# A change to a kernel

A Trainium2 kernel in Tile. Each change is traced through the code before it is run; then its result is given, and at the end why.

## The inputs

From the reference program:

~~~python
D_MODEL = 2048
BATCH = 1
SEQ = 256
DEPTH = 1
N_META = 16
N_BRANCH = 4
BRANCH_WIDTH = D_MODEL // 4
LRU_WIDTH = BRANCH_WIDTH
LRU_HEADS = 4
LRU_BLOCK = LRU_WIDTH // LRU_HEADS
LRU_CONV = 4
LRU_C = 8.0
POOL_WINDOWS = (2, 4, 8, 16)
POOL_WIDTH = BRANCH_WIDTH
POOL_GROUP = POOL_WIDTH // len(POOL_WINDOWS)
HGRN_HEADS = 4
HGRN_KDIM = 128
HGRN_VDIM = BRANCH_WIDTH // HGRN_HEADS
HGRN_KWIDTH = HGRN_HEADS * HGRN_KDIM
HGRN_VWIDTH = HGRN_HEADS * HGRN_VDIM
HGRN_CHUNK = 64
DIFF_HEADS = 4
DIFF_HEAD_DIM = 64
DIFF_VDIM = 2 * DIFF_HEAD_DIM
DIFF_QK_WIDTH = DIFF_HEADS * 2 * DIFF_HEAD_DIM
DIFF_V_WIDTH = DIFF_HEADS * DIFF_VDIM
ATTN_BLOCK = 128
REL_BUCKETS = 32
REL_MAX_DIST = 128
FFN_HIDDEN = ((8 * D_MODEL // 3 + 255) // 256) * 256
SPLIT_WIDTHS = (LRU_WIDTH, LRU_WIDTH, POOL_WIDTH, HGRN_KWIDTH, HGRN_KWIDTH, HGRN_VWIDTH, HGRN_VWIDTH, DIFF_QK_WIDTH, DIFF_QK_WIDTH, DIFF_V_WIDTH, N_BRANCH * D_MODEL)
N_IN = sum(SPLIT_WIDTHS)
_first_inputs = setup_inputs
~~~

The reference program's inputs, by name, type and shape:

~~~text
x: float32 [1, 256, 2048]
meta_tokens: float32 [16, 2048]
rel_bias: float32 [32, 4]
hgrn_lower_bounds: float32 [1, 512]
norm_mix_pre: float32 [1, 2048]
norm_mix_post: float32 [1, 2048]
norm_ffn_pre: float32 [1, 2048]
norm_ffn_post: float32 [1, 2048]
w_in: float32 [1, 2048, 13312]
lru_conv_w: float32 [1, 4, 512]
lru_conv_b: float32 [1, 512]
lru_w_a: float32 [1, 4, 128, 128]
lru_b_a: float32 [1, 512]
lru_w_x: float32 [1, 4, 128, 128]
lru_b_x: float32 [1, 512]
lru_lambda: float32 [1, 512]
pool_w: float32 [1, 4, 128, 128]
pool_scale: float32 [1, 512]
hgrn_norm: float32 [1, 128]
diff_lambda: float32 [1, 4, 64]
diff_subln: float32 [1, 128]
w_branch: float32 [1, 4, 512, 2048]
w_out: float32 [1, 2048, 2048]
ffn_w_gu: float32 [1, 2048, 11264]
ffn_w_down: float32 [1, 5632, 2048]
~~~

## The kernel

This version passes the check below.

~~~python
import math
from contextlib import ExitStack, contextmanager
import numpy as np
import concourse.bass as bass
import concourse.tile as tile
from concourse import mybir
from concourse._compat import with_exitstack
F32 = mybir.dt.float32
F32R = mybir.dt.float32r
U32 = mybir.dt.uint32
AF = mybir.ActivationFunctionType
ALU = mybir.AluOpType
AX = mybir.AxisListType
P = 128
D = 2048
KC = D // P
NM = 16
NS = 256
T = NM + NS
H = 4
FF = 5632
NB = FF // 512
EPS = 1e-6
LAMBDA_INIT = 0.8 - 0.6 * math.exp(-0.3 * 0)
NEG = -1.0e30
LEVELS = (64, 32, 16, 8, 4, 2, 1)
NR = 400
N_WARM = 10
RSTD_AT = 4
N_WARM2 = 10
LAG = 2
ZW = H * T
C_NMIX, C_NFFN, C_CW, C_CB, C_BA, C_BX, C_LAM, C_PSC, C_LB, C_HN, C_SUB = (
    0, 16, 32, 48, 52, 56, 60, 64, 68, 72, 73)
NPRM = 74
K_ID, K_REV, K_MASK = 0, 128, 256
NCST = 256 + 64 * len(LEVELS)
LRU_X, LRU_G, POOL_U, HQ, HF, HI, HOG, DQ, DK, DV = range(10)
class Weights:
    def __init__(self, nc, pools, units, pairs):
        self.nc, self.units = nc, units
        self.raw, self.spl = pools
        self.ahead = 4
        self.order = [(i, h) for i in range(len(units)) for h in range(2)]
        for i in pairs:
            self.order[2 * i:2 * i + 4] = [(i, 0), (i + 1, 0), (i, 1), (i + 1, 1)]
        self.at = {x: n for n, x in enumerate(self.order)}
        self.loaded, self.parts = {}, {}
        self.loaded_to = self.split_to = 0
    def load(self, upto):
        while self.loaded_to < min(upto, len(self.units)):
            i = self.loaded_to
            t = self.loaded[i] = self.raw.tile([P, 2048], F32, tag="raw", name=f"raw{i}")
            w = 512 if i == 2 else 2048
            for c in range(0, 2048, w):
                self.nc.sync.dma_start(out=t[:, c:c + w], in_=self.units[i][:, c:c + w])
            self.loaded_to += 1
    def steps(self):
        i, h = self.order[self.split_to]
        self.split_to += 1
        self.load(i + 1)
        n = 2 if i < 3 else 1
        w = 1024 // n
        hi = self.spl.tile([P, 1024], F32R, tag="wh", name=f"wh{i}_{h}")
        lo = self.spl.tile([P, 1024], F32R, tag="wl", name=f"wl{i}_{h}")
        self.parts[i, h] = hi, lo
        for q in range(n):
            s = slice(q * w, (q + 1) * w)
            r = self.loaded[i][:, h * 1024 + q * w: h * 1024 + (q + 1) * w]
            self.last_hi = self.nc.scalar.activation(hi[:, s], r, AF.Copy)
            e = self.nc.gpsimd if i == 0 else self.nc.vector
            self.last_lo = e.tensor_tensor(lo[:, s], r, hi[:, s].bitcast(F32), op=ALU.subtract)
            yield
    def split(self, upto):
        while self.split_to < min(upto, len(self.order)):
            for _ in self.steps():
                pass
    def get(self, i):
        self.load(i + 4)
        self.split(max(self.at[i, 0], self.at[i, 1]) + 1 + self.ahead)
        return self.parts.pop((i, 0)), self.parts.pop((i, 1))
@with_exitstack
def hybrid_block(ctx: ExitStack, tc: tile.TileContext, xT, xtok, prm, cst, lw, dlam, relb, onehot,
                 wpost, w_in, w_g, w_br, w_out, w_gu, w_dn, out):
    nc = tc.nc
    cp = ctx.enter_context(tc.tile_pool(name="cp", bufs=1))
    xp = ctx.enter_context(tc.tile_pool(name="xp", bufs=1))
    rawp = ctx.enter_context(tc.tile_pool(name="rawp", bufs=3))
    splp = ctx.enter_context(tc.tile_pool(name="splp", bufs=5))
    zp = ctx.enter_context(tc.tile_pool(name="zp", bufs=17))
    gp = ctx.enter_context(tc.tile_pool(name="gp", bufs=6))
    tp = ctx.enter_context(tc.tile_pool(name="tp", bufs=2))
    pm = ctx.enter_context(tc.tile_pool(name="pm", bufs=4, space=bass.MemoryType.PSUM))
    px = ctx.enter_context(tc.tile_pool(name="px", bufs=4, space=bass.MemoryType.PSUM))
    dp = ctx.enter_context(tc.tile_pool(name="dp", bufs=1, space=bass.MemoryType.DRAM))
    V, S, G, PE = nc.vector, nc.scalar, nc.gpsimd, nc.tensor
    def z(name, shape=(P, ZW), dtype=F32):
        return zp.tile(list(shape), dtype, tag="z", name=name)
    def g4(name, shape=(P, 1024), dtype=F32):
        return gp.tile(list(shape), dtype, tag="g", name=name)
    def t4(name, shape=(P, 1024), dtype=F32):
        return tp.tile(list(shape), dtype, tag="t", name=name)
    def mm(name, shape=(P, 512)):
        return pm.tile(list(shape), F32, tag="mm", name=name)
    def mx(name, shape=(P, 512)):
        return px.tile(list(shape), F32, tag="mx", name=name)
    def small(name, shape, dtype=F32):
        return cp.tile(list(shape), dtype, tag=name, name=name)
    units = [w_in[p * 4 + b] for p in (HF, HQ, HI, HOG, DQ, DK, DV, LRU_X, LRU_G, POOL_U) for b in range(4)]
    n_branch = len(units)
    STASH = 6
    gate_order = [(n, k) for n in range(4) for k in range(4)]
    sched = [("gate", x) for x in gate_order[:STASH]]
    for n in range(4):
        sched.append(("proj", n))
        sched += [("gate", x) for x in gate_order[STASH + 4 * n:STASH + 4 * n + 4]]
    for kind, x in sched:
        if kind == "gate":
            i = 4 * (4 * x[1] + x[0])
            units += [w_g[i + g] for g in range(4)]
        else:
            units += [w_br[4 * k + x] for k in range(4)]
    u_out = len(units)
    units += [w_out[i] for i in range(16)]
    u_gu = len(units)
    for j in range(NB):
        units += [w_gu[4 * i + g] for i in (j, NB + j) for g in range(4)]
    u_dn = len(units)
    units += [w_dn[i] for i in range(44)]
    W = Weights(nc, (rawp, splp), units, (0,))
    prm_t = small("prm", [P, NPRM])
    nc.sync.dma_start(out=prm_t, in_=prm)
    def col(c, n=1):
        return prm_t[:, c:c + n]
    ones = small("ones", [P, P])
    G.memset(ones, 1.0)
    c_mh = small("c_mh", [P, 1])
    G.memset(c_mh, -0.5)
    tbl = small("tbl", [P, 1])
    S.activation(tbl, ones[:, :1], AF.Sqrt)
    warm = mx("warm")
    for i in range(N_WARM):
        PE.matmul(warm[:, :P], lhsT=ones, rhs=ones, start=True, stop=True)
    def rsqrt(out_, var, shape):
        G.tensor_tensor(out_, var, c_mh.broadcast_to(list(shape)), op=ALU.pow)
    xs = xp.tile([P, 2, KC, T], F32R, tag="xs", name="xs")
    xh, xl = xs[:, 0], xs[:, 1]
    xr = []
    raw = [rawp.tile([P, 2048], F32, tag="raw", name=f"raw{i}") for i in range(2)]
    for i in range(4):
        t = z(f"xr{i}", (P, 4, T))
        w = 2 if i == 0 else 4
        for j in range(0, 4, w):
            nc.sync.dma_start(out=t[:, j:j + w, :], in_=xT[:, 4 * i + j:4 * i + j + w, :])
            if j == 0:
                for k in range(2):
                    nc.sync.dma_start(out=raw[k][:, 512 * i:512 * i + 512], in_=units[k][:, 512 * i:512 * i + 512])
        xr.append(t)
    for k in range(2):
        W.loaded[k] = raw[k]
    W.loaded_to = 2
    W.load(3)
    cst_t = small("cst", [P, NCST])
    nc.sync.dma_start(out=cst_t, in_=cst)
    ident = cst_t[:, K_ID:K_ID + P]
    rev = cst_t[:, K_REV:K_REV + P]
    first = [W.steps() for _ in range(4)]
    for kc in range(KC):
        if kc % 4 == 0:
            for g in first[kc // 8 * 2:kc // 8 * 2 + 2]:
                next(g)
        r = xr[kc // 4][:, kc % 4, :]
        x_act = S.activation(xh[:, kc, :], r, AF.Copy, scale=col(C_NMIX + kc))
        x_dve = V.scalar_tensor_tensor(xl[:, kc, :], r, col(C_NMIX + kc), xh[:, kc, :].bitcast(F32),
                                       op0=ALU.mult, op1=ALU.subtract)
    for g in first:
        for _ in g:
            pass
    W.split(5)
    x_done = x_act, x_dve, W.last_hi, W.last_lo
    rstd = small("rstd", [P, T])
    rhalf = small("rhalf", [P, 2])
    sq = [z(f"xsq{i}", (P, 4, T)) for i in range(4)]
    for i in range(2):
        G.tensor_tensor(sq[i], xr[i], xr[i], op=ALU.mult)
    def make_rstd():
        for i in range(2, 4):
            S.activation(sq[i], xr[i], AF.Square)
        yield
        V.tensor_tensor(sq[0], sq[0], sq[1], op=ALU.add)
        V.tensor_tensor(sq[2], sq[2], sq[3], op=ALU.add)
        yield
        V.tensor_tensor(sq[0], sq[0], sq[2], op=ALU.add)
        V.tensor_tensor(sq[0][:, 0:2, :], sq[0][:, 0:2, :], sq[0][:, 2:4, :], op=ALU.add)
        V.tensor_tensor(sq[0][:, 0, :], sq[0][:, 0, :], sq[0][:, 1, :], op=ALU.add)
        yield
        yield
        yield
        ps = mx("ps_ssq")
        PE.matmul(ps[:, :T], lhsT=ones, rhs=sq[0][:, 0, :], start=True, stop=True)
        for t in range(2):
            PE.matmul(ps[:, T + t:T + t + 1], lhsT=sq[0][:, 0, NM + t * P:NM + (t + 1) * P], rhs=ones[:, :1], start=True, stop=True)
        V.tensor_scalar(out=rstd, in0=ps[:, :T], scalar1=1.0 / D, scalar2=EPS, op0=ALU.mult, op1=ALU.add)
        r0, r1 = sq[1][:, 0, :], sq[1][:, 1, :]
        S.activation(r0, rstd, AF.Sqrt)
        V.reciprocal(r0, r0)
        V.tensor_tensor(r1, r0, r0, op=ALU.mult)
        V.scalar_tensor_tensor(r1, r1, -0.5, rstd, op0=ALU.mult, op1=ALU.mult)
        V.scalar_tensor_tensor(rstd, r1, 1.5, r0, op0=ALU.add, op1=ALU.mult)
        V.tensor_scalar(out=rhalf, in0=ps[:, T:T + 2], scalar1=1.0 / D, scalar2=EPS, op0=ALU.mult, op1=ALU.add)
        rsqrt(rhalf, rhalf, (P, 2))
        V.tensor_scalar_mul(rhalf, rhalf, 0.5)
    def passes(ps, hi, l, c, v, kc, n_kc=KC):
        a, b = hi[:, c * P:(c + 1) * P], l[:, c * P:(c + 1) * P]
        first, last = kc == 0, kc == n_kc - 1
        if len(ps.shape) == 2:
            PE.matmul(ps, lhsT=a, rhs=v[:, 0, :], start=first, stop=False)
            PE.matmul(ps, lhsT=a, rhs=v[:, 1, :], start=False, stop=False)
            PE.matmul(ps, lhsT=b, rhs=v[:, 0, :], start=False, stop=last)
        elif last:
            PE.matmul(ps[:, 1, :], lhsT=b, rhs=v[:, 0, :], start=False, stop=False)
            PE.matmul(ps, lhsT=a, rhs=v, start=False, stop=True)
        else:
            PE.matmul(ps, lhsT=a, rhs=v, start=first, stop=False)
            PE.matmul(ps[:, 1, :], lhsT=b, rhs=v[:, 0, :], start=False, stop=False)
    def blocks(us, ps_aps, ranges):
        parts = [W.get(u) for u in us]
        for h in range(2):
            for c in range(8):
                kc = 8 * h + c
                for pt, ps_ap, (lo, n) in zip(parts, ps_aps, ranges):
                    passes(ps_ap, *pt[h], c, xs[:, :, kc, lo:lo + n], kc)
            if h == 0:
                mixers.tick()
    def block(ps_ap, u, lo, n):
        blocks([u], [ps_ap], [(lo, n)])
    def two(t):
        return t.rearrange("p (a n) -> p a n", a=2)
    def split_to(hi, lo, src, scale=None):
        if scale is None:
            i = S.activation(hi, src, AF.Copy)
            V.tensor_tensor(lo, src, hi.bitcast(F32), op=ALU.subtract)
        else:
            i = S.activation(hi, src, AF.Copy, scale=scale)
            V.scalar_tensor_tensor(lo, src, scale, hi.bitcast(F32), op0=ALU.mult, op1=ALU.subtract)
        return i
    zt = {}
    yt = {}
    def alloc_y(k):
        yt[k] = [z(f"y{k}_{i}", (P, 2, 2, NS), F32R) for i in range(2)]
    def put_y(k, src, scale=None, tok=slice(None)):
        for i, y in enumerate(yt[k]):
            split_to(y[:, 0, :, tok], y[:, 1, :, tok], src[:, 2 * i:2 * i + 2, :], scale)
    def R4(t):
        return t.rearrange("p (h t) -> p h t", h=H)
    def mixer_c():
        yield 1
        lbt = small("lbt", [P, 28])
        e0, lb, la_, l1b, omb = (lbt[:, 4 * i:4 * i + 4] for i in range(5))
        V.tensor_tensor(e0, col(C_LB, 4), col(C_LB, 4), op=ALU.subtract)
        S.activation(e0, e0, AF.Exp)
        yield
        V.reciprocal(lb, e0)
        V.tensor_tensor(lb, lb, e0, op=ALU.mult)
        V.tensor_tensor(lb, lb, lb, op=ALU.subtract)
        t5 = lbt[:, 20:24]
        V.tensor_scalar(out=t5, in0=lb, scalar1=0.0, scalar2=NEG, op0=ALU.is_equal, op1=ALU.mult)
        V.tensor_scalar_max(la_, lb, 1e-37)
        V.tensor_scalar(out=omb, in0=lb, scalar1=-1.0, scalar2=1.0, op0=ALU.mult, op1=ALU.add)
        yield 4
        f = zt[HF]
        m = z("c_m", (P, H, T))
        V.scalar_tensor_tensor(m, f, -1.0, f, op0=ALU.mult, op1=ALU.max)
        yield
        S.activation(m, m, AF.Exp, scale=-1.0)
        S.activation(m, m, AF.Ln, bias=1.0)
        S.activation(la_, la_, AF.Ln)
        S.activation(l1b, omb, AF.Ln)
        yield
        yield
        ls = z("c_ls", (P, H, T))
        V.tensor_tensor(la_, la_, t5, op=ALU.add)
        V.scalar_tensor_tensor(ls, f, 0.0, m, op0=ALU.min, op1=ALU.subtract)
        yield
        def bc(v):
            return v.unsqueeze(2).broadcast_to([P, H, T])
        k, dd = f, m
        V.tensor_tensor(k, ls, f, op=ALU.subtract)
        G.tensor_tensor(ls, ls, bc(l1b), op=ALU.add)
        yield
        S.activation(k, k, AF.Exp)
        G.tensor_tensor(dd, ls, bc(la_), op=ALU.subtract)
        yield
        V.scalar_tensor_tensor(dd, dd, -1.0, dd, op0=ALU.mult, op1=ALU.max)
        G.tensor_tensor(k, k, bc(omb), op=ALU.mult)
        yield
        S.activation(dd, dd, AF.Exp, scale=-1.0)
        V.tensor_tensor(ls, ls, bc(la_), op=ALU.max)
        S.activation(dd, dd, AF.Ln, bias=1.0)
        msk = z("c_msk", (P, H, T))
        G.memset(msk, 1.0)
        for t0 in (0, NM, NM + P):
            G.memset(msk[:, :, t0:t0 + 1], 0.0)
        yield
        yield
        V.tensor_tensor(ls, ls, dd, op=ALU.add)
        yield
        b = z("c_b", (P, H, T))
        flat = lambda t: t.rearrange("p h t -> p (h t)")
        V.tensor_tensor_scan(flat(b), flat(msk), flat(ls), 0.0, op0=ALU.mult, op1=ALU.add)
        yield 8
        q = zt[HQ]
        kR, bR, kA, bA = k[:, :, NM:], b[:, :, NM:], k[:, :, :NM], b[:, :, :NM]
        acc = z("c_acc", (P, 8, P))
        psd = [mx(f"psd{i}", (P, 4, P)) for i in range(2)]
        for i in range(8):
            h, c = i // 2, i % 2
            PE.matmul(psd[i // 4][:, i % 4, :], lhsT=kR[:, h, c * P:(c + 1) * P],
                      rhs=q[:, h, c * P:(c + 1) * P], start=True, stop=True)
        def halves(t, w):
            v = t.rearrange("p h (n a w) -> p h n a w", a=2, w=w)
            return v[:, :, :, 0, :], v[:, :, :, 1, :]
        def level_exp(w):
            e = z(f"c_e{w}", (P, H, NS))
            el, er = halves(e, w)
            bl, br = halves(bR, w)
            ref = bl[:, :, :, w - 1:w].broadcast_to([P, H, P // w, w])
            V.tensor_tensor(el, ref, bl, op=ALU.subtract)
            V.tensor_tensor(er, br, ref, op=ALU.subtract)
            S.activation(e, e, AF.Exp)
            return e
        def level_mul(e, w):
            el, er = halves(e, w)
            V.tensor_tensor(el, el, halves(kR, w)[0], op=ALU.mult)
            V.tensor_tensor(er, er, halves(q, w)[1], op=ALU.mult)
        def level_mm(e, w):
            ps = mx(f"psl{w}", (P, 8, 64 // w, w))
            e8 = e.rearrange("p h (c t) -> p (h c) t", c=2)
            for i in range(8):
                PE.matmul(ps[:, i], lhsT=e8[:, i, :], rhs=e8[:, i, :].rearrange("p (n a w) -> p n a w", a=2, w=w)[:, :, 1, :],
                          start=True, stop=True)
            return ps
        def level_put(ps, li, w):
            mk = cst_t[:, K_MASK + 64 * li:K_MASK + 64 * li + 64].bitcast(U32)
            mk = mk.rearrange("p (n w) -> p n w", w=w).unsqueeze(1).broadcast_to([P, 8, 64 // w, w])
            V.copy_predicated(acc.rearrange("p i (n a w) -> p i n a w", a=2, w=w)[:, :, :, 1, :], mk, ps)
        es, pss = {}, {}
        n = len(LEVELS)
        for i in range(n + 3):
            if i == 1:
                for j in range(2):
                    V.tensor_tensor(acc[:, 4 * j:4 * j + 4, :], psd[j], ident.unsqueeze(1).broadcast_to([P, 4, P]), op=ALU.mult)
            if 3 <= i:
                level_put(pss.pop(i - 3), i - 3, LEVELS[i - 3])
            if 2 <= i < n + 2:
                pss[i - 2] = level_mm(es.pop(i - 2), LEVELS[i - 2])
            yield
            if 1 <= i < n + 1:
                level_mul(es[i - 1], LEVELS[i - 1])
            if i < n:
                yield
                es[i] = level_exp(LEVELS[i])
            yield
        qe = z("c_qe", (P, H, NS))
        S.activation(qe, bR, AF.Exp)
        kb = z("c_kb", (P, 768))
        ke, ka, ka2 = R4(kb[:, :512]), R4(kb[:, 512:576]), R4(kb[:, 576:640])
        eb = kb[:, 640:644]
        bl4 = bR[:, :, P - 1:P]
        V.tensor_tensor(ke, bl4.broadcast_to([P, H, P]), bR[:, :, :P], op=ALU.subtract)
        V.tensor_tensor(ka, bA[:, :, NM - 1:NM].broadcast_to([P, H, NM]), bA, op=ALU.subtract)
        V.tensor_copy(eb.unsqueeze(2), bl4)
        yield
        G.tensor_tensor(qe, qe, q, op=ALU.mult)
        S.activation(kb[:, :576], kb[:, :576], AF.Exp)
        S.activation(eb, eb, AF.Exp)
        yield
        V.tensor_tensor(ke, ke, kR[:, :, :P], op=ALU.mult)
        G.tensor_tensor(ka, ka, kA, op=ALU.mult)
        G.tensor_tensor(ka2, ka, eb.unsqueeze(2).broadcast_to([P, H, NM]), op=ALU.mult)
        yield
        yield
        xa = z("c_xa", (P, 1024))
        psa = [mx(f"psa{i}", (NM, 2, NS)) for i in range(2)]
        for h in range(H):
            PE.matmul(psa[h // 2][:, h % 2, :P], lhsT=ka[:, h, :], rhs=qe[:, h, :P], start=True, stop=True)
            PE.matmul(psa[h // 2][:, h % 2, P:], lhsT=ka2[:, h, :], rhs=qe[:, h, P:], start=True, stop=True)
        yield
        for i in range(2):
            V.tensor_copy(xa[:NM, 512 * i:512 * i + 512], psa[i].rearrange("p h t -> p (h t)"))
        xa4 = R4(xa[:NM])
        xb = z("c_xb", (P, 1024))
        psb = mx("psb", (P, H, P))
        for h in range(H):
            PE.matmul(psb[:, h, :], lhsT=ke[:, h, :], rhs=qe[:, h, P:], start=True, stop=True)
        yield
        V.tensor_copy(xb[:, :512], psb.rearrange("p h t -> p (h t)"))
        xb4 = R4(xb[:, :512])
        yield 12
        v = zt[HI]
        pv = mx("pvA", (NM, H, P))
        for h in range(H):
            PE.transpose(out=pv[:, h, :], in_=v[:, h, :NM], identity=ident)
        yield
        V.tensor_copy(xb[:NM, 512:1024], pv.rearrange("p h t -> p (h t)"))
        va = R4(xb[:NM, 512:1024])
        vt = z("c_vt", (P, 2, H, P))
        for c in range(2):
            pv = mx(f"pv{c}", (P, H, P))
            for h in range(H):
                PE.transpose(out=pv[:, h, :], in_=v[:, h, NM + c * P:NM + (c + 1) * P], identity=ident)
            yield
            V.tensor_copy(vt[:, c], pv)
        yield
        on = z("c_on", (P, 2, H, P))
        st = small("c_st", [P, 16])
        po = []
        for c in range(2):
            ps = mx(f"po{c}", (P, H, P))
            for h in range(H):
                PE.matmul(ps[:, h, :], lhsT=acc[:, 2 * h + c, :], rhs=vt[:, c, h, :], start=True, stop=False)
                if c:
                    PE.matmul(ps[:, h, :], lhsT=xb4[:, h, :], rhs=vt[:, 0, h, :], start=False, stop=False)
                PE.matmul(ps[:, h, :], lhsT=xa4[:, h, c * P:(c + 1) * P], rhs=va[:, h, :], start=False, stop=True)
            yield
            S.activation(on[:, c], ps, AF.Square)
            po.append(ps)
        yield
        V.tensor_reduce(out=st[:, 0:8], in_=on.rearrange("p c h v -> p (c h) v"), axis=AX.X, op=ALU.add)
        V.tensor_scalar(out=st[:, 8:16], in0=st[:, 0:8], scalar1=1.0 / P, scalar2=EPS, op0=ALU.mult, op1=ALU.add)
        rsqrt(st[:, 8:16], st[:, 8:16], (P, 8))
        yield
        for c in range(2):
            V.tensor_tensor(on[:, c], po[c], st[:, 8 + 4 * c:12 + 4 * c].unsqueeze(2).broadcast_to([P, H, P]), op=ALU.mult)
        yield 16
        og = zt[HOG]
        th = z("c_th", (P, H, NS))
        S.activation(th, og, AF.Tanh, scale=0.5)
        hw = small("hw", [P, 1])
        V.tensor_scalar_mul(hw, col(C_HN), 0.5)
        yield
        V.scalar_tensor_tensor(th, th, 1.0, og, op0=ALU.add, op1=ALU.mult)
        for c in range(2):
            pt = mx(f"pt{c}", (P, H, P))
            for h in range(H):
                PE.transpose(out=pt[:, h, :], in_=on[:, c, h, :], identity=ident)
            yield
            sl = th[:, :, c * P:(c + 1) * P]
            V.scalar_tensor_tensor(sl, pt, hw, sl, op0=ALU.mult, op1=ALU.mult)
        yield
        alloc_y(2)
        put_y(2, th)
        yield
    lamt = small("lamt", [P, 4])
    def mixer_d():
        yield 12
        rb = small("rb", [32, H])
        nc.gpsimd.dma_start(out=rb, in_=relb)
        oh = z("d_oh", (32, T))
        nc.gpsimd.dma_start(out=oh, in_=onehot)
        dl = z("d_dl", (P, 256))
        nc.gpsimd.dma_start(out=dl, in_=bass.AP(tensor=dlam.tensor, offset=dlam.offset, ap=[[0, P], [1, 256]]))
        rr = z("d_rr", (H, NR))
        G.memset(rr, NEG)
        yield 16
        pr = mx("d_pr")
        PE.matmul(pr[:H, :T], lhsT=rb, rhs=oh, start=True, stop=True)
        d4 = dl.rearrange("p (i d) -> p i d", i=4)
        V.tensor_tensor(d4[:, 0, :], d4[:, 0, :], d4[:, 1, :], op=ALU.mult)
        V.tensor_tensor(d4[:, 1, :], d4[:, 2, :], d4[:, 3, :], op=ALU.mult)
        V.tensor_reduce(out=lamt[:, 0:2], in_=d4[:, 0:2, :], axis=AX.X, op=ALU.add)
        yield
        V.tensor_copy(rr[:, :T], pr[:H, :T])
        rd = dp.tile([H, NR], F32, tag="rd", name="rd")
        nc.gpsimd.dma_start(out=rd, in_=rr)
        S.activation(lamt[:, 0:2], lamt[:, 0:2], AF.Exp)
        yield
        V.tensor_tensor(lamt[:, 2:3], lamt[:, 1:2], lamt[:, 0:1], op=ALU.subtract)
        V.tensor_scalar_add(lamt[:, 2:3], lamt[:, 2:3], -LAMBDA_INIT)
        bias = []
        for c, (off, n) in enumerate(((128, NM + P), (0, T))):
            bt = z(f"d_bias{c}", (P, H, n))
            nc.gpsimd.dma_start(out=bt, in_=bass.AP(tensor=rd.tensor, offset=rd.offset + off, ap=[[1, P], [NR, H], [1, n]]))
            bias.append(bt)
        yield 24
        q, k = zt[DQ], zt[DK]
        st = small("d_st", [P, 48])
        od = z("d_on", (P, 2, H, P))
        vt = None
        lgs = {}
        def logits(c, n):
            lg = lgs[c] = [z(f"d_lg{c}{i}", (P, H, n)) for i in range(2)]
            todo = []
            for h in range(H):
                for m in range(2):
                    ps = mx(f"d_ps{c}{h}{m}")
                    pr_ = slice(64 * m, 64 * m + 64)
                    PE.matmul(ps[:, :n], lhsT=q[pr_, h, c * P:(c + 1) * P], rhs=k[pr_, h, :n], start=True, stop=True)
                    todo.append((m, h, ps))
                yield
                for m, h_, ps in todo:
                    V.tensor_tensor_reduce(out=lg[m][:, h_, :], in0=ps[:, :n], in1=bias[c][:, h_, :], scale=1.0, scalar=-3e38,
                                           op0=ALU.add, op1=ALU.max, accum_out=st[:, 4 * m + h_:4 * m + h_ + 1])
                todo = []
            V.tensor_scalar_mul(st[:, 8:16], st[:, 0:8], -1.0)
            yield
            for m in range(2):
                for h in range(H):
                    i = 4 * m + h
                    S.activation(lg[m][:, h, :], lg[m][:, h, :], AF.Exp, bias=st[:, 8 + i:9 + i],
                                 accum_out=st[:, 16 + i:17 + i])
                yield
            V.reciprocal(st[:, 24:32], st[:, 16:24])
            V.tensor_scalar(out=st[:, 28:32], in0=st[:, 28:32], scalar1=lamt[:, 2:3], scalar2=None, op0=ALU.mult)
            r0 = st[:, 24:28].unsqueeze(2).broadcast_to([P, H, n])
            G.tensor_tensor(lg[0], lg[0], r0, op=ALU.mult)
            yield
            for h in range(H):
                V.scalar_tensor_tensor(lg[0][:, h, :], lg[1][:, h, :], st[:, 28 + h:29 + h], lg[0][:, h, :],
                                       op0=ALU.mult, op1=ALU.add)
            yield
        for c, n in enumerate((NM + P, T)):
            yield from logits(c, n)
            if vt is None:
                yield 28
                v = zt[DV]
                va = z("d_va", (NM, H, P))
                pv = mx("d_pvA", (NM, H, P))
                for h in range(H):
                    PE.transpose(out=pv[:, h, :], in_=v[:, h, :NM], identity=ident)
                yield
                V.tensor_copy(va, pv)
                vt = z("d_vt", (P, 2, H, P))
                for cc in range(2):
                    pv = mx(f"d_pv{cc}", (P, H, P))
                    for h in range(H):
                        PE.transpose(out=pv[:, h, :], in_=v[:, h, NM + cc * P:NM + (cc + 1) * P], identity=ident)
                    yield
                    V.tensor_copy(vt[:, cc], pv)
            lg = lgs.pop(c)
            wt = z(f"d_wt{c}", (P, c + 1, H, P))
            wa = z(f"d_wa{c}", (NM, H, P))
            pw = mx(f"d_pwA{c}", (NM, H, P))
            for h in range(H):
                PE.transpose(out=pw[:, h, :], in_=lg[0][:, h, :NM], identity=rev)
            yield
            V.tensor_copy(wa, pw)
            for cc in range(c + 1):
                pw = mx(f"d_pw{c}{cc}", (P, H, P))
                for h in range(H):
                    PE.transpose(out=pw[:, h, :], in_=lg[0][:, h, NM + cc * P:NM + (cc + 1) * P], identity=rev)
                yield
                V.tensor_copy(wt[:, cc], pw)
            yield
            ps = mx(f"d_po{c}", (P, H, P))
            for h in range(H):
                PE.matmul(ps[:, h, :], lhsT=wa[:, h, :], rhs=va[:, h, :], start=True, stop=False)
                for cc in range(c + 1):
                    PE.matmul(ps[:, h, :], lhsT=wt[:, cc, h, :], rhs=vt[:, cc, h, :], start=False, stop=cc == c)
            yield
            S.activation(od[:, c], ps, AF.Square)
            yield
            V.tensor_reduce(out=st[:, 32 + 4 * c:36 + 4 * c], in_=od[:, c], axis=AX.X, op=ALU.add)
            rs = st[:, 40 + 4 * c:44 + 4 * c]
            V.tensor_scalar(out=rs, in0=st[:, 32 + 4 * c:36 + 4 * c], scalar1=1.0 / P, scalar2=EPS, op0=ALU.mult, op1=ALU.add)
            rsqrt(rs, rs, (P, 4))
            yield
            V.tensor_tensor(od[:, c], ps, rs.unsqueeze(2).broadcast_to([P, H, P]), op=ALU.mult)
            yield
        alloc_y(3)
        sw = small("sw", [P, 1])
        V.tensor_scalar_mul(sw, col(C_SUB), 1.0 - LAMBDA_INIT)
        for c in range(2):
            pt = mx(f"d_pt{c}", (P, H, P))
            for h in range(H):
                PE.transpose(out=pt[:, h, :], in_=od[:, c, h, :], identity=ident)
            yield
            sl = slice(c * P, (c + 1) * P)
            put_y(3, pt, sw, sl)
    def mixer_a():
        yield 24
        a = small("a_sp", [P, 32])
        e, s, s2, po, sp, m8, p8, hb = (a[:, 4 * i:4 * i + 4] for i in range(8))
        lam = col(C_LAM, 4)
        V.scalar_tensor_tensor(e, lam, -1.0, lam, op0=ALU.mult, op1=ALU.max)
        V.tensor_scalar_min(e, e, 87.0)
        yield
        S.activation(e, e, AF.Exp, scale=-1.0)
        yield
        V.tensor_scalar_add(s, e, 2.0)
        V.reciprocal(s, s)
        V.tensor_tensor(s, s, e, op=ALU.mult)
        V.tensor_tensor(s2, s, s, op=ALU.mult)
        V.tensor_scalar(out=po, in0=s2, scalar1=2.0 / 17, scalar2=2.0 / 15, op0=ALU.mult, op1=ALU.add)
        for c in (13, 11, 9, 7, 5, 3, 1):
            V.tensor_tensor(po, po, s2, op=ALU.mult)
            V.tensor_scalar_add(po, po, 2.0 / c)
        V.tensor_tensor(po, po, s, op=ALU.mult)
        V.tensor_scalar(out=sp, in0=lam, scalar1=-1.0, scalar2=0.0, op0=ALU.mult, op1=ALU.max)
        V.tensor_tensor(sp, sp, po, op=ALU.add)
        V.tensor_scalar_mul(m8, sp, -8.0)
        V.tensor_scalar_mul(p8, sp, 8.0)
        V.tensor_scalar_mul(hb, col(C_BX, 4), 0.5)
        yield 32
        u = zt[LRU_X]
        xc = z("a_xc", (P, H, T))
        for b in range(4):
            cw = [col(C_CW + 4 * b + j) for j in range(4)]
            V.tensor_scalar(out=xc[:, b, :], in0=u[:, b, :], scalar1=cw[3], scalar2=col(C_CB + b), op0=ALU.mult, op1=ALU.add)
            for j in (2, 1, 0):
                sh = 3 - j
                V.scalar_tensor_tensor(xc[:, b, sh:], u[:, b, :T - sh], cw[j], xc[:, b, sh:], op0=ALU.mult, op1=ALU.add)
            yield
        r = z("a_r", (P, H, T))
        ti = z("a_i", (P, H, T))
        for b in range(4):
            ps = mx(f"a_pr{b}")
            PE.matmul(ps[:, :T], lhsT=lwt(b), rhs=xc[:, b, :], start=True, stop=True)
            ps2 = mx(f"a_pi{b}")
            PE.matmul(ps2[:, :T], lhsT=lwt(4 + b), rhs=xc[:, b, :], start=True, stop=True)
            yield
            V.tensor_scalar(out=r[:, b, :], in0=ps[:, :T], scalar1=col(C_BA + b), scalar2=-80.0, op0=ALU.add, op1=ALU.max)
            S.activation(ti[:, b, :], ps2[:, :T], AF.Tanh, bias=hb[:, b:b + 1], scale=0.5)
        yield
        S.activation(r, r, AF.Exp, scale=-1.0)
        V.scalar_tensor_tensor(ti, ti, 1.0, xc, op0=ALU.add, op1=ALU.mult)
        yield
        V.tensor_scalar_add(r, r, 1.0)
        for b in range(4):
            V.reciprocal(r[:, b, :], r[:, b, :])
            yield
        th, aa = xc, z("a_a", (P, H, T))
        for b in range(4):
            S.activation(aa[:, b, :], r[:, b, :], AF.Exp, scale=m8[:, b:b + 1])
        yield
        for b in range(4):
            S.activation(th[:, b, :], r[:, b, :], AF.Tanh, scale=p8[:, b:b + 1])
        a2 = r
        G.tensor_tensor(a2, aa, aa, op=ALU.mult)
        yield
        yield
        V.scalar_tensor_tensor(a2, a2, 1.0, th, op0=ALU.add, op1=ALU.mult)
        V.tensor_scalar_max(a2, a2, 1e-37)
        yield
        f2 = lambda t: t.rearrange("p h t -> p (h t)")
        S.activation(a2, a2, AF.Sqrt)
        G.memset(aa[:, :, 0:1], 0.0)
        yield
        yield
        V.scalar_tensor_tensor(ti, a2, 0.5, ti, op0=ALU.mult, op1=ALU.mult)
        hh = a2
        V.tensor_tensor_scan(f2(hh), f2(aa), f2(ti), 0.0, op0=ALU.mult, op1=ALU.add)
        yield 36
        g = zt[LRU_G]
        w = z("a_w", (P, H, NS))
        G.tensor_tensor(w, g, g, op=ALU.mult)
        yield
        V.tensor_scalar(out=w, in0=w, scalar1=0.044715, scalar2=1.0, op0=ALU.mult, op1=ALU.add)
        V.tensor_tensor(w, w, g, op=ALU.mult)
        yield
        S.activation(w, w, AF.Tanh, scale=math.sqrt(2.0 / math.pi))
        yield
        V.scalar_tensor_tensor(w, w, 1.0, g, op0=ALU.add, op1=ALU.mult)
        V.tensor_tensor(w, w, hh[:, :, NM:], op=ALU.mult)
        yield
        alloc_y(0)
        put_y(0, w, 0.5)
    def mixer_b():
        yield 40
        u = zt[POOL_U]
        s = z("b_s", (P, H, T))
        s2 = z("b_s2", (P, H, T))
        pl = z("b_p", (P, H, NS))
        G.tensor_tensor(s[:, :, 1:], u[:, :, 1:], u[:, :, :T - 1], op=ALU.add)
        yield
        G.tensor_tensor(s2[:, 1:, 3:], s[:, 1:, 3:], s[:, 1:, 1:T - 2], op=ALU.add)
        V.scalar_tensor_tensor(pl[:, 0, :], s[:, 0, NM:], 1.0 / 2, u[:, 0, NM:], op0=ALU.mult, op1=ALU.subtract)
        yield
        G.tensor_tensor(s[:, 2:, 7:], s2[:, 2:, 7:], s2[:, 2:, 3:T - 4], op=ALU.add)
        V.scalar_tensor_tensor(pl[:, 1, :], s2[:, 1, NM:], 1.0 / 4, u[:, 1, NM:], op0=ALU.mult, op1=ALU.subtract)
        yield
        G.tensor_tensor(s2[:, 3, 15:], s[:, 3, 15:], s[:, 3, 7:T - 8], op=ALU.add)
        V.scalar_tensor_tensor(pl[:, 2, :], s[:, 2, NM:], 1.0 / 8, u[:, 2, NM:], op0=ALU.mult, op1=ALU.subtract)
        yield
        V.scalar_tensor_tensor(pl[:, 3, :], s2[:, 3, NM:], 1.0 / 16, u[:, 3, NM:], op0=ALU.mult, op1=ALU.subtract)
        alloc_y(1)
        for i in range(0, 4, 2):
            yield
            pss = []
            for j in (i, i + 1):
                ps = mx(f"b_ps{j}")
                PE.matmul(ps[:, :NS], lhsT=lwt(8 + j), rhs=pl[:, j, :], start=True, stop=True)
                pss.append(ps)
            yield
            for j, ps in zip((i, i + 1), pss):
                y = yt[1][j // 2]
                split_to(y[:, 0, j % 2, :], y[:, 1, j % 2, :], ps[:, :NS], col(C_PSC + j))
    @contextmanager
    def behind(*instructions):
        with ExitStack() as es:
            for i in instructions:
                es.enter_context(tc.issue_after(i.ins))
            yield
    class Mixers:
        def __init__(self):
            self.gens = [[g, 0] for g in (mixer_c(), mixer_d(), mixer_a(), mixer_b())]
            self.done = 0
        def tick(self, width=2):
            with behind(*x_done):
                next(rs, None)
            n = 0
            for e in list(self.gens):
                if e[1] <= self.done:
                    try:
                        with behind(*x_done):
                            e[1] = next(e[0]) or 0
                    except StopIteration:
                        self.gens.remove(e)
                    n += 1
                    if n == width:
                        return
    rs = make_rstd()
    mixers = Mixers()
    lwz = None
    def lwt(k):
        return lwz[k // 6][:, k % 6, :]
    def evacuate(p, b, ps, lo, n):
        if n == T:
            V.tensor_tensor(zt[p][:, b, :], ps[:, :n], rstd[:, lo:lo + n], op=ALU.mult)
            return
        o, r = zt[p][:, b, :], rstd[:, lo:lo + n]
        ps = two(ps)
        if p == DQ:
            o = o.rearrange("p (c t) -> p c t", c=2)[:, :, ::-1]
            r = r.rearrange("p (c t) -> p c t", c=2)
            hi, lo = (ps[:, k, :].rearrange("p (c t) -> p c t", c=2) for k in range(2))
        else:
            hi, lo = ps[:, 0, :], ps[:, 1, :]
        S.activation(o, lo, AF.Copy)
        V.tensor_tensor(o, hi, o, op=ALU.add)
        V.scalar_tensor_tensor(o, o, 0.125 if p == DQ else 1.0, r, op0=ALU.mult, op1=ALU.mult)
    held = []
    for i in range(n_branch):
        p, b = (HF, HQ, HI, HOG, DQ, DK, DV, LRU_X, LRU_G, POOL_U)[i // 4], i % 4
        real = p in (HQ, HOG, DQ, LRU_G)
        lo, n = (NM, NS) if real else (0, T)
        if b == 0:
            zt[p] = z(f"z{p}", (P, H, n))
        if i == 0:
            pair = [mm(f"ps_b{k}") for k in range(2)]
            blocks([0, 1], [t[:, :T] for t in pair], [(0, T)] * 2)
        elif i >= 2:
            ps = mx(f"ps_b{i}") if i < RSTD_AT else mm(f"ps_b{i}")
            block(two(ps) if real else ps[:, :n], i, lo, n)
        if i < 2:
            ps = pair[i]
        if i < RSTD_AT:
            held.append((p, b, ps, lo, n))
        else:
            evacuate(p, b, ps, lo, n)
        if i == RSTD_AT - 1:
            for h in held:
                evacuate(*h)
        if i == 26:
            lwz = [z(f"lw{j}", (P, 6, P)) for j in range(2)]
            for j in range(2):
                nc.gpsimd.dma_start(out=lwz[j], in_=lw[:, 6 * j:6 * j + 6, :])
        mixers.done = i + 1
        mixers.tick()
    gates = {}
    mgh, mgl = [None] * 4, [None] * 4
    u = n_branch
    def xstat(ps, u0, n_units, lhs, apart=0, tick=None):
        apart = min(apart, n_units)
        steps = [(g, h, t) for g in range(n_units - apart) for h in range(2) for t in range(2)]
        steps += [(g, h, t) for t in range(2) for g in range(n_units - apart, n_units) for h in range(2)]
        got = {}
        for g, h, t in steps:
            if g not in got:
                got[g] = W.get(u0 + g)
            for c in range(2):
                kc = 4 * g + 2 * h + c
                product(ps[t], *lhs(kc, t), got[g][h], c, kc == 0, kc == 4 * n_units - 1)
            if tick and t:
                tick()
    def product(ps, a, b, parts, c, first, last):
        wh, wl = (w[:, c * 512:(c + 1) * 512] for w in parts)
        PE.matmul(ps, lhsT=a, rhs=wh, start=first, stop=False)
        PE.matmul(ps, lhsT=b, rhs=wh, start=False, stop=False)
        PE.matmul(ps, lhsT=a, rhs=wl, start=False, stop=last)
    def tok(t):
        return slice(t * P, (t + 1) * P)
    def to_channels(name, src, hi, lo, scale=None):
        for i in range(2):
            pt = mx(f"{name}{i}", (P, 2, NS))
            for c in range(2):
                for t in range(2):
                    o = (2 * i + c) * P
                    PE.transpose(out=pt[:, c, tok(t)], in_=src[:, t, o:o + P], identity=ident)
            split_to(hi[:, 2 * i:2 * i + 2, :], lo[:, 2 * i:2 * i + 2, :], pt, scale)
    def do_gate(n, k, u):
        gt = gates[n, k] = g4(f"gt{n}{k}", (P, 2, 512))
        ps = [mm(f"ps_g{n}{k}{t}") for t in range(2)]
        xstat(ps, u, 4, lambda kc, t: (xs[:, 0, kc, NM + t * P:NM + (t + 1) * P], xs[:, 1, kc, NM + t * P:NM + (t + 1) * P]),
              tick=mixers.tick)
        for t in range(2):
            S.activation(gt[:, t, :], ps[t], AF.Tanh, scale=rhalf[:, t:t + 1])
        return u + 4
    def do_proj(n, u):
        gts = [gates.pop((n, k)) for k in range(4)]
        for k in range(4):
            ps = [(mm, mx)[k % 2](f"ps_p{n}{k}{t}") for t in range(2)]
            y = yt[k]
            xstat(ps, u + k, 1, lambda kc, t: (y[kc // 2][:, 0, kc % 2, tok(t)], y[kc // 2][:, 1, kc % 2, tok(t)]))
            for t in range(2):
                V.scalar_tensor_tensor(gts[k][:, t, :], gts[k][:, t, :], 1.0, ps[t], op0=ALU.add, op1=ALU.mult)
            if k % 2:
                G.tensor_tensor(gts[k - 1], gts[k - 1], gts[k], op=ALU.add)
        G.tensor_tensor(gts[0], gts[0], gts[2], op=ALU.add)
        mgh[n] = z(f"mgh{n}", (P, 4, NS), F32R)
        mgl[n] = z(f"mgl{n}", (P, 4, NS), F32R)
        return u + 4, lambda: to_channels(f"pt_m{n}", gts[0], mgh[n], mgl[n], 0.5)
    turns = []
    for kind, x in sched:
        while kind == "proj" and mixers.gens:
            mixers.tick()
        if kind == "gate":
            u = do_gate(*x, u)
            while turns:
                turns.pop()()
        else:
            u, turn_m = do_proj(x, u)
            turns.append(turn_m)
    assert u == u_out
    wb = [z(f"wb{i}", (P, 1024)) for i in range(2)]
    for i in range(2):
        nc.gpsimd.dma_start(out=wb[i], in_=bass.AP(tensor=wpost.tensor, offset=wpost.offset + 1024 * i, ap=[[0, P], [1, 1024]]))
    xt = []
    for i in range(4):
        t = z(f"xt{i}", (P, 1024))
        nc.gpsimd.dma_start(out=t, in_=xtok[:, i // 2, (i % 2) * 1024:(i % 2 + 1) * 1024])
        xt.append(t)
    st = small("st", [P, 32])
    def mean_eps(dst, src):
        V.tensor_reduce(out=dst, in_=src, axis=AX.X, op=ALU.add)
        V.tensor_scalar(out=dst, in0=dst, scalar1=1.0 / D, scalar2=EPS, op0=ALU.mult, op1=ALU.add)
    def last_root(dst, src, base):
        V.tensor_scalar(out=dst, in0=src, scalar1=1.0 / D, scalar2=base, op0=ALU.mult, op1=ALU.add)
        rsqrt(dst, dst, (P, 1))
    def c1(i):
        return st[:, i:i + 1]
    hd = dp.tile([2, P, D], F32, tag="hd", name="hd")
    def weigh(n, t):
        hs = h1[2 * t + n // 2][:, (n % 2) * 512:(n % 2 + 1) * 512]
        V.tensor_tensor(hs, ps[t], wb[n // 2][:, (n % 2) * 512:(n % 2 + 1) * 512], op=ALU.mult)
    def last_turn():
        while turns:
            turns.pop()()
    for n in range(4):
        ps = [mm(f"ps_o{n}{t}") for t in range(2)]
        if n == 3:
            W.ahead = 3
        xstat(ps, u_out + 4 * n, 4, lambda kc, t: (mgh[kc // 4][:, kc % 4, tok(t)], mgl[kc // 4][:, kc % 4, tok(t)]), 1,
              last_turn)
        if n == 0:
            h1 = [z(f"h1_{j}", (P, 1024)) for j in range(4)]
        if n < 3:
            for t in range(2):
                jk = t4(f"jk{n}{t}", (P, 512))
                S.activation(jk, ps[t], AF.Square, accum_out=c1(4 * t + n))
                weigh(n, t)
                if n == 2:
                    mean_eps(c1(24 + t), st[:, 4 * t:4 * t + 3])
    def residual(t, lo, n):
        i, s = 2 * t + lo // 1024, slice(lo % 1024, lo % 1024 + n)
        return V.scalar_tensor_tensor(h1[i][:, s], h1[i][:, s], c1(8 + t), xt[i][:, s], op0=ALU.mult, op1=ALU.add)
    def residual2(t, lo, n):
        i, s = 2 * t + lo // 1024, slice(lo % 1024, lo % 1024 + n)
        S.activation(h1[i][:, s], h1[i][:, s], AF.Copy, scale=c1(8 + t))
        G.tensor_tensor(h1[i][:, s], h1[i][:, s], xt[i][:, s], op=ALU.add)
    h2 = xp.tile([P, 2, KC, NS], F32R, tag="xs", name="h2")
    h2h, h2l = h2[:, 0], h2[:, 1]
    def h2_at(kc, t):
        return h2h[:, kc, tok(t)], h2l[:, kc, tok(t)]
    def keep_warm(name, n):
        ps = mx(name)
        for i in range(n):
            PE.matmul(ps[:, :P], lhsT=ones, rhs=ones, start=True, stop=True)
    def turn(k0):
        pt = mx(f"pt_h{k0}", (P, 2, NS))
        for t in range(2):
            if k0 == 0 and t == 1:
                keep_warm("warm2", N_WARM2)
            for c in range(2):
                o = ((k0 + c) % 8) * P
                PE.transpose(out=pt[:, c, t * P:(t + 1) * P], in_=h1[2 * t + k0 // 8][:, o:o + P], identity=ident)
        return pt
    first_ps = [mm(f"ps_f0g{t}") for t in range(2)]
    with tc.manual_schedule(engines={mybir.EngineType.DVE, mybir.EngineType.Activation, mybir.EngineType.PE}):
        for t in range(2):
            jk = t4(f"jk3{t}", (P, 512))
            S.activation(jk, ps[t], AF.Square, accum_out=c1(4 * t + 3))
            last_root(c1(8 + t), c1(4 * t + 3), c1(24 + t))
            residual(t, 0, 256)
            if t == 0:
                residual(0, 256, 256)
                residual(0, 512, 512)
        later = {0: [lambda: residual(1, 256, 256), lambda: residual(1, 512, 512)],
                 1: [lambda: residual2(0, 1024, 512), lambda: residual2(1, 1024, 512), lambda: weigh(3, 0)],
                 2: [lambda: weigh(3, 1)],
                 3: [lambda: residual2(0, 1536, 512), lambda: residual2(1, 1536, 512)]}
        for p in range(8 + LAG):
            if p < 8:
                pt = turn(2 * p)
                for c in range(2):
                    last = S.activation(h2h[:, 2 * p + c, :], pt[:, c, :], AF.Copy, scale=col(C_NFFN + 2 * p + c))
                for f in later.get(p, ()):
                    f()
                if 2 <= p < 7:
                    W.split(W.split_to + 1)
                for c in range(2):
                    kc = 2 * p + c
                    V.scalar_tensor_tensor(h2l[:, kc, :], pt[:, c, :], col(C_NFFN + kc), h2h[:, kc, :].bitcast(F32),
                                           op0=ALU.mult, op1=ALU.subtract)
            if p >= LAG:
                for kc in (2 * (p - LAG), 2 * (p - LAG) + 1):
                    for t in range(2):
                        product(first_ps[t], *h2_at(kc, t), W.parts[u_gu + kc // 4, kc // 2 % 2], kc % 2, kc == 0, kc == KC - 1)
    W.ahead = 4
    for t in range(2):
        for j in range(2):
            i = 2 * t + j
            nc.gpsimd.dma_start(out=hd[t, :, 1024 * j:1024 * j + 1024], in_=h1[i])
    def ffn_root():
        for t in range(2):
            for j in range(4):
                i, s = 2 * t + j // 2, slice(j % 2 * 512, j % 2 * 512 + 512)
                S.activation(xt[i][:, s], h1[i][:, s], AF.Square, accum_out=c1(4 * t + j))
            mean_eps(c1(10 + t), st[:, 4 * t:4 * t + 4])
        rsqrt(st[:, 10:12], st[:, 10:12], (P, 2))
    hid_h, hid_l = [], []
    def gate_part(j, ps):
        ft = t4(f"ft{j}", (P, 2, 512))
        for t in range(2):
            S.activation(ft[:, t, :], ps[t], AF.Silu, scale=c1(10 + t))
        return ft
    def swiglu(j, ft, ps):
        for t in range(2):
            V.scalar_tensor_tensor(ft[:, t, :], ps[t], c1(10 + t), ft[:, t, :], op0=ALU.mult, op1=ALU.mult)
        for k, lst in ((2 * j, hid_h), (2 * j + 1, hid_l)):
            lst.append((z if k < 17 else g4)(f"hid{k}", (P, 4, NS), F32R))
        return lambda: to_channels(f"pt_f{j}", ft, hid_h[j], hid_l[j])
    with behind(last):
        ffn_root()
    for j in range(NB):
        if j == 0:
            for g in range(4):
                for h in range(2):
                    del W.parts[u_gu + g, h]
            ps = first_ps
        else:
            ps = [mm(f"ps_f{j}g{t}") for t in range(2)]
            xstat(ps, u_gu + 8 * j, 4, h2_at, tick=last_turn)
        ft = gate_part(j, ps)
        ps = [mm(f"ps_f{j}u{t}") for t in range(2)]
        xstat(ps, u_gu + 8 * j + 4, 4, h2_at)
        turns.append(swiglu(j, ft, ps))
    yb = xp.tile([P, 4, D], F32, tag="xs", name="yb")
    y2, hb_ = yb[:, 0:2], yb[:, 2:4]
    nc.gpsimd.dma_start(out=hb_, in_=hd.rearrange("t p d -> p t d"))
    for n in range(4):
        wt = t4(f"wf{n}", (P, 1024))
        nc.gpsimd.dma_start(out=wt[:, :512], in_=bass.AP(tensor=wpost.tensor, offset=wpost.offset + D + 512 * n, ap=[[0, P], [1, 512]]))
        ps = [mm(f"ps_d{n}{t}") for t in range(2)]
        xstat(ps, u_dn + 11 * n, 11, lambda kc, t: (hid_h[kc // 4][:, kc % 4, tok(t)], hid_l[kc // 4][:, kc % 4, tok(t)]),
              2 if n == 3 else 1, last_turn)
        for t in range(2):
            S.activation(wt[:, 512:], ps[t], AF.Square, scale=c1(10 + t), accum_out=c1(16 + 4 * t + n))
            if n == 3:
                last_root(c1(28 + t), c1(16 + 4 * t + n), c1(26 + t))
            V.scalar_tensor_tensor(y2[:, t, 512 * n:512 * n + 512], ps[t], c1(10 + t), wt[:, :512], op0=ALU.mult, op1=ALU.mult)
            if n == 2:
                mean_eps(c1(26 + t), st[:, 16 + 4 * t:19 + 4 * t])
            if n == 3:
                for j in range(4):
                    s = slice(512 * j, 512 * j + 512)
                    if t == 1 and j == 3:
                        S.activation(y2[:, t, s], y2[:, t, s], AF.Copy, scale=c1(28 + t))
                        G.tensor_tensor(y2[:, t, s], y2[:, t, s], hb_[:, t, s], op=ALU.add)
                    else:
                        V.scalar_tensor_tensor(y2[:, t, s], y2[:, t, s], c1(28 + t), hb_[:, t, s], op0=ALU.mult, op1=ALU.add)
                    nc.sync.dma_start(out=out[t, :, s], in_=y2[:, t, s])
def _bucket():
    n = np.arange(T)
    nf = np.maximum(n, 1).astype(np.float32)
    large = 16 + (np.log(nf / np.float32(16)) / np.float32(math.log(8.0)) * np.float32(16)).astype(np.int32)
    return np.where(n < 16, n, np.minimum(large, 31))
def _constants():
    c = np.zeros((P, NCST), np.float32)
    c[:, K_ID:K_ID + P] = np.eye(P, dtype=np.float32)
    c[:, K_REV:K_REV + P] = np.eye(P, dtype=np.float32)[::-1]
    s = np.arange(P)
    for i, w in enumerate(LEVELS):
        j = np.arange(64)
        tt = (j // w) * 2 * w + w + j % w
        ok = (s[:, None] // (2 * w) == tt[None, :] // (2 * w)) & (s[:, None] // w % 2 == 0)
        c[:, K_MASK + 64 * i:K_MASK + 64 * (i + 1)] = ok
    oh = np.zeros((32, T), np.float32)
    oh[_bucket()[::-1], np.arange(T)] = 1.0
    return c, oh
def _host(a):
    f = np.ascontiguousarray
    x, meta = a["x"][0], a["meta_tokens"]
    xa = np.concatenate([meta, x], 0)
    prm = np.zeros((P, NPRM), np.float32)
    def put(c, v):
        v = v.reshape(-1, P).T
        prm[:, c:c + v.shape[1]] = v
    put(C_NMIX, a["norm_mix_pre"][0])
    put(C_NFFN, a["norm_ffn_pre"][0])
    prm[:, C_CW:C_CW + 16] = a["lru_conv_w"][0].reshape(4, 4, P).transpose(2, 1, 0).reshape(P, 16)
    put(C_CB, a["lru_conv_b"][0])
    put(C_BA, a["lru_b_a"][0])
    put(C_BX, a["lru_b_x"][0])
    put(C_LAM, a["lru_lambda"][0])
    put(C_PSC, a["pool_scale"][0])
    put(C_LB, a["hgrn_lower_bounds"][0])
    put(C_HN, a["hgrn_norm"][0])
    put(C_SUB, a["diff_subln"][0])
    cst, oh = _constants()
    lw = np.concatenate([a["lru_w_a"][0], a["lru_w_x"][0], a["pool_w"][0]], 0).transpose(1, 0, 2)
    def stationary(w):
        return f(w.reshape(KC, P, -1, P).transpose(2, 1, 0, 3)).reshape(-1, P, 2048)
    def moving(w):
        k = w.shape[0]
        return f(w.reshape(k // 512, 4, P, -1, 512).transpose(3, 0, 2, 1, 4)).reshape(-1, P, 2048)
    w_in = a["w_in"][0]
    return {
        "xT": f(xa.T.reshape(KC, P, T).transpose(1, 0, 2)),
        "xtok": f(x.reshape(2, P, D).transpose(1, 0, 2)),
        "prm": prm, "cst": cst, "lw": f(lw), "dlam": f(a["diff_lambda"][0].reshape(1, 256)),
        "relb": f(a["rel_bias"]), "onehot": oh,
        "wpost": f(np.stack([a["norm_mix_post"][0], a["norm_ffn_post"][0]])),
        "w_in": stationary(w_in[:, :40 * P]), "w_g": moving(w_in[:, 40 * P:]),
        "w_br": np.concatenate([moving(w) for w in a["w_branch"][0]], 0), "w_out": moving(a["w_out"][0]),
        "w_gu": moving(a["ffn_w_gu"][0]), "w_dn": moving(a["ffn_w_down"][0]),
    }
def kernel(**inputs):
    import concourse.bacc as _bacc
    from concourse.bass_utils import run_bass_kernel_spmd as _run
    arrays = _host({k: np.asarray(v) for k, v in inputs.items()})
    nc = _bacc.Bacc("TRN2", target_bir_lowering=False, num_devices=1)
    args, named = [], {}
    for name, a in arrays.items():
        named[f"in_{name}"] = a
        args.append(nc.dram_tensor(f"in_{name}", a.shape, mybir.dt.from_np(a.dtype), kind="ExternalInput").ap())
    o = nc.dram_tensor("out_0", (2, P, D), F32, kind="ExternalOutput").ap()
    with tile.TileContext(nc, schedule_with_timeline_sim=True) as tc:
        hybrid_block(tc, *args, o)
    r = _run(nc, [named], core_ids=[0])
    return r.results[0]["out_0"].reshape(1, NS, D)
~~~

## The check

Each version is built for the chip and then run in the instruction-level simulator with its race detector on. The run must end, and the outputs must be finite and agree with the reference within bounds. A version can fail by a data race, a semaphore race, a deadlock, NaN or inf, wrong values, a read of memory that it has not written, or a refusal by the build. The simulator fills memory that was never written with NaN and refuses most reads of bytes that still belong to an earlier tile. Tile gives a tile its slot at its first write; tiles of one tag take their slots in the order in which the code first writes them, while other ready work may be reordered; a deadlock over slots is found when the kernel is built.

## Change 1, to the kernel above

~~~diff
--- before.py
+++ after.py
@@ -68,8 +68,7 @@
             s = slice(q * w, (q + 1) * w)
             r = self.loaded[i][:, h * 1024 + q * w: h * 1024 + (q + 1) * w]
             self.last_hi = self.nc.scalar.activation(hi[:, s], r, AF.Copy)
-            e = self.nc.gpsimd if i == 0 else self.nc.vector
-            self.last_lo = e.tensor_tensor(lo[:, s], r, hi[:, s].bitcast(F32), op=ALU.subtract)
+            self.last_lo = self.nc.vector.tensor_tensor(lo[:, s], r, hi[:, s].bitcast(F32), op=ALU.subtract)
             yield
     def split(self, upto):
         while self.split_to < min(upto, len(self.order)):
@@ -181,19 +180,17 @@
     rstd = small("rstd", [P, T])
     rhalf = small("rhalf", [P, 2])
     sq = [z(f"xsq{i}", (P, 4, T)) for i in range(4)]
-    for i in range(2):
-        G.tensor_tensor(sq[i], xr[i], xr[i], op=ALU.mult)
     def make_rstd():
-        for i in range(2, 4):
+        for i in range(4):
             S.activation(sq[i], xr[i], AF.Square)
-        yield
+            if i % 2:
+                yield
         V.tensor_tensor(sq[0], sq[0], sq[1], op=ALU.add)
         V.tensor_tensor(sq[2], sq[2], sq[3], op=ALU.add)
         yield
         V.tensor_tensor(sq[0], sq[0], sq[2], op=ALU.add)
         V.tensor_tensor(sq[0][:, 0:2, :], sq[0][:, 0:2, :], sq[0][:, 2:4, :], op=ALU.add)
         V.tensor_tensor(sq[0][:, 0, :], sq[0][:, 0, :], sq[0][:, 1, :], op=ALU.add)
-        yield
         yield
         yield
         ps = mx("ps_ssq")
~~~

### Trace

1. The diff, hunk by hunk.
   - Hunk 1, `Weights.steps`: the `lo` subtract for unit 0 moves from GpSimd to VectorE. It touches tags `raw`, `wh`, `wl`; shapes and slices are unchanged.
   - Hunk 2a: the two GpSimd multiplies writing `sq[0]` and `sq[1]` before `make_rstd` are removed (tag `z`).
   - Hunk 2b: the ScalarE Square loop now covers `i` = 0..3, with a yield after `i` = 1 and `i` = 3.
   - Hunk 2c: one of the three yields before `ps = mx("ps_ssq")` is removed.

2. Hunk 1, operands. `self.nc.vector.tensor_tensor(lo[:, s], r, hi[:, s].bitcast(F32), op=ALU.subtract)` has all three operands in SBUF, on 128 partitions from partition 0, and the float32r output is the one units 1 and up already write on this engine. Both inputs start in quadrant 0, so the cross-quadrant hang that the Trainium skill gives under "VectorE: DVE Perf Modes" does not arise. The operands are legal.

3. Hunk 1, order. Can VectorE now wait on something behind it? `first` holds four lazy generators. At `kc`=0 the first two take order entries (0,0) and (1,0), columns 0:512. At `kc`=4 they take 512:1024. At `kc`=8 the other two take (0,1) and (1,1), columns 1024:1536, and at `kc`=12 columns 1536:2048. Each subtract needs its raw DMA and the ScalarE copy just before it; neither needs VectorE work still to come. `wl` has 5 buffers, and `W.split(5)` brings exactly five `wl` tiles: wl0_0, wl1_0, wl0_1, wl1_1, wl2_0. None waits for a release, and first-write order is unchanged. Closed by `bufs=5` and the code order hi then lo.

4. Does `x_done` change meaning? `W.last_lo` is taken after `W.split(5)`, whose last step is unit 2, half 0. That ran on VectorE before and still does, so the four instructions and their engines are the same.

5. Hunk 2a: who writes `sq[0]` and `sq[1]` before they are read? The loop emits Square for 0 and 1 on the first `next(rs)`, and 2 and 3 on the second. The first reader is `V.tensor_tensor(sq[0], sq[0], sq[1], op=ALU.add)` on the third. Every byte is written first, and Tile draws the ScalarE-to-VectorE wait from the tile accesses. Square of a [128, 4, 272] float32 tile is the instruction already used for tiles 2 and 3.

6. Hunks 2b and 2c: does the rstd work come late? The old yields were one after the squares, one after the adds and three after the fold, so the matmuls came in the sixth `next`. The new ones are two in the loop, one after the adds and two after the fold: five again, with the matmuls in the sixth.
   Ticks: block 0 gives one inside and one at the end of `i`=0 (2). `i`=1 gives one (3). `i`=2 gives two (5). Inside `block` for `i`=3, after `h == 0`, comes the sixth. Only then does `if i == RSTD_AT - 1` call `evacuate(*h)`, which reads `rstd`. So `rstd` and `rhalf` are written in code before their first reader, with exactly the former count.

7. Slots of tag `z`. Could another `z` tile be first written between `sq[1]` and `sq[2]`? `zt[HF]` is first written by the evacuation at `i`=3. `mixer_c` writes only `lbt` until `yield 4`; `mixer_d` stops at `yield 12`, and the other two mixers stop at later marks. The order stays xr0..3, sq0..3, zHF. That is 8 tiles of 17 during the squares, so no slot waits. `xr[2]` and `xr[3]` are released one tick later, at the second tick, before any further `z` demand.

8. Can `behind(*x_done)` form a cycle with the new squares? The NoSync edges put ScalarE squares behind the ScalarE members `x_act` and `W.last_hi`. Those depend on DMAs, `prm_t` and raw tiles, and `W.last_hi` on a `wh` slot (5 buffers, five tiles); none depends on `sq`. No cycle.

9. Later reuse: `r0, r1 = sq[1][:, 0, :], sq[1][:, 1, :]` overwrites `sq[1]` after VectorE has added it into `sq[0]`. The ScalarE write `S.activation(r0, rstd, AF.Sqrt)` follows through `rstd`, which depends on that sum. The ordering holds.

10. Numbers: does Square on ScalarE lose accuracy? The Trainium skill's "ScalarE: Activation LUTs" lists square with a 1-ULP budget and gives fp32 internal compute. Half the sum already used it, so the mean over 2048 moves only at rounding level. The function appears as filler where the tables need it, and the load is placed by the build.

11. PSUM is untouched: `ps_ssq` is first written in the same tick, after `ps_b2` and `ps_b3` take their `mx` slots, as before. GpSimd still performs the `rsqrt` for `rhalf`, and `c_mh` stays.

12. Weighing: the riskiest new access is the VectorE read of `sq[0]` and `sq[1]` now that the early writer is gone. It closes at `for i in range(4): S.activation(sq[i], xr[i], AF.Square)` two ticks earlier, and the removed yield balances the added one so `rstd` still precedes `evacuate(*h)`. No fault was found; the forecast is that the version passes.

Verdict before the run: it passes the check (chance of passing: 96 in 100).

### Result

The version passed the check. It also gave the right result on a Trainium2 chip.

## Why change 1 passed

A near version read memory that it had not written, or went out of bounds:

~~~text
RuntimeError: Attempt to read data for sbuf tensor rstd_192 (id: 29) accessed memory that's uninitialized
~~~

From that version to this one:

~~~diff
--- before.py
+++ after.py
@@ -192,5 +192,4 @@
         V.tensor_tensor(sq[0][:, 0:2, :], sq[0][:, 0:2, :], sq[0][:, 2:4, :], op=ALU.add)
         V.tensor_tensor(sq[0][:, 0, :], sq[0][:, 0, :], sq[0][:, 1, :], op=ALU.add)
-        yield
         yield
         yield
~~~

The easiest break was the count of `yield` lines in `make_rstd`. `mixers.tick` advances it once per call. `i`=0 gives two calls, `i`=1 one and `i`=2 two. The sixth falls inside `block` for `i`=3, at `if h == 0:`. Straight after that block, `for h in held:` calls `evacuate(*h)`, which reads `rstd`. The code that writes `rstd` must therefore be issued by the sixth `next(rs, None)`.

In this version five yields precede `ps = mx("ps_ssq")`: two from `if i % 2:`, one after the paired adds and two after the fold. The write of `rstd` comes in the sixth call.

The near version has three yields after the fold, hence six in all. Its matmuls and the write of `rstd` move to the seventh call, the `mixers.tick()` that ends `i`=3, after `evacuate(*h)`. That fits the message, which names `rstd_192` as uninitialized; the reading instruction is not named, but the evacuation of the held blocks is the only code outside `make_rstd` that reads `rstd` before that call. The rule comes from the code and the message: a read issued before its writer has nothing to wait for. Dropping one `yield` restores the order.

The trace in hindsight. The forecast was right. Step 6 decided it: it counted five yields before and after, put the matmuls in the sixth `next`, and placed `evacuate(*h)` after that tick. The near version's message confirms how tight the count is, since a single extra `yield` breaks it. The pass and the correct chip result settle the doubts of steps 3 and 7 over slots, of step 8 over a cycle and of step 10 over accuracy. Step 10 leaves the placing of the table load to the build, which is not printed. Its remark that Square appears as filler is unsupported: the page it cites names relu, copy, identity and abs as the functions present in every set, and does not name square there.

To carry over. When work is moved into a generator that is advanced a fixed number of times, recount its yields up to each write and compare them with the advances issued before the first reader of that result.
